# A change to a kernel

A Trainium2 kernel in raw Bass. Each change is traced through the code before it is run; then its result is given, and at the end why.

## The inputs

From the reference program:

~~~python
D_MODEL = 1024
BATCH = 1
SEQ = 512
DEPTH = 1
MEM_LEN = 256
CONV_WIDTH = D_MODEL // 2
CONV_K = 3
ATT_HEADS = 8
HEAD_DIM = 64
ATT_WIDTH = ATT_HEADS * HEAD_DIM
KV_GROUPS = 2
Q_PER_KV = ATT_HEADS // KV_GROUPS
KV_WIDTH = KV_GROUPS * HEAD_DIM
MIX_WIDTH = CONV_WIDTH + ATT_WIDTH
CMP_BLOCK = 32
CMP_STRIDE = 16
CMP_HIDDEN = 256
SLC_BLOCK = 64
N_SELECT = 16
WINDOW = 512
Q_BLOCK = 128
ROPE_THETA = 10000.0
X_HEADS = 4
X_HEAD_DIM = D_MODEL // X_HEADS
D_FF = -(-8 * D_MODEL // (3 * 256)) * 256
EPS = 1e-6
FORCE = 1e4
W_IN_COLS = 3 * CONV_WIDTH + ATT_WIDTH + 6 * KV_WIDTH + 3 * ATT_HEADS
GRID_W = 64
MEM_TOKENS = 256
MLSTM_HEADS = 4
MLSTM_QK_DIM = 64
MLSTM_V_DIM = 128
MLSTM_CHUNK = 64
MLSTM_CONV = 5
NA_HEADS = 8
NA_HEAD_DIM = 32
NA_WIN_ROWS = 8
NA_WIN_COLS = 16
MEM_HEADS = 4
MEM_HEAD_DIM = 64
N_BRANCH = 3
D_FF_2 = 4 * D_MODEL
MLSTM_QK_W = MLSTM_HEADS * MLSTM_QK_DIM
MLSTM_V_W = MLSTM_HEADS * MLSTM_V_DIM
NA_W = NA_HEADS * NA_HEAD_DIM
def setup_inputs(seed=0):
    out = dict(first_inputs(seed))
    for name, value in second_inputs(seed + 1).items():
        if name != "x":
            out[name + "_2"] = value
    return out
def setup_inputs(seed=0):
    import zlib
    import numpy as np
    out = dict(_drawn_inputs(seed))
    spreads = {}
    factors = {'pe_kc': 4.69,
     'conv_b_2': 8.0,
     'b_igate_2': 40.398,
     'g_mlstm_2': 3.849,
     'g_na_q_2': 8.0,
     'g_na_k_2': 8.0,
     'rpb_2': 48.682,
     'g_mem_2': 8.0,
     'g_mem_q_2': 8.0,
     'g_mem_k_2': 8.0}
    for name, (base, spread) in spreads.items():
        noise = np.random.default_rng([zlib.crc32(name.encode()), seed]).standard_normal(out[name].shape)
        drawn = base * np.exp(spread * noise) if base else spread * noise
        out[name] = __import__('jax').numpy.asarray(drawn.astype(out[name].dtype))
    for name, factor in factors.items():
        out[name] = (out[name] * factor).astype(out[name].dtype)
    return out
~~~

## The kernel

This version passes the check below. Parts that the changes do not touch are left out, as marked.

~~~python
from contextlib import ExitStack
import numpy as np
import concourse.bass as bass
from concourse import mybir
F32 = mybir.dt.float32
F32R = mybir.dt.float32r
I32 = mybir.dt.int32
ALU = mybir.AluOpType
ACT = mybir.ActivationFunctionType
X = mybir.AxisListType.X
P = 128
D, S, MEM = 1024, 512, 256
KT, ST, MT = D // P, S // P, MEM // P
EPS = 1e-6
HD = 64
GROUPS, PER_GROUP = 2, 4
CMP, CSTRIDE = 32, 16
NCMP = (S - CMP) // CSTRIDE + 1
# ... lines 19 to 22 left out
NEG = -1e30
# ... lines 24 to 26 left out
RAW, HL = 3, 2
NH, ND = 8, 32
GW = 64
NWIN = 16
ROFF, COFF = 15, 31
LH, LQ, LV = 4, 64, 128
MH, MD = 4, 64
# ... lines 34 to 42 left out
class Chunk:
    def __init__(self, group, srcs, kts, cols, split=True):
        self.group, self.srcs, self.kts, self.cols, self.split = group, srcs, kts, cols, split
        self.tiles = []
class Group:
    def __init__(self, name, mode, readers):
        self.name, self.mode, self.readers = name, mode, readers
        self.chunks, self.tiles = [], []
class Plan:
# ... lines 52 to 61 stand in the diff
            self.rank[r] += 1
            ranks[r] = self.rank[r]
        self.tiles.append((bank, before, ranks))
        self.bank_owner[bank] = n
        g.tiles.append(n)
        return n
    def chunk(self, g, c):
        c.n = len(self.chunks)
        self.chunks.append(c)
        g.chunks.append(c)
    def group(self, name, mode, readers):
        g = self.groups[name] = Group(name, mode, readers)
        return g
    def columns(self, name, w, cols, readers="A"):
        g = self.group(name, "T", readers)
        for c0 in cols:
            c = Chunk(g, [(0, 8, 0, 256, w[:, c0:c0 + 256])], list(range(8)), 256)
            for m in range(2):
                c.tiles.append((self.tile(g), True, True, m, list(range(8))))
            self.chunk(g, c)
    def rows(self, name, w, c0, halves, ntok, readers="A", k0=0, kts=8):
# ... lines 83 to 94 left out
def make_plan(a):
# ... lines 96 to 109 left out
        tiles = [p.tile(g), p.tile(g)]
# ... lines 111 to 121 left out
    for s, (k0, n) in enumerate(((0, 8), (8, 8), (16, 6))):
        g = p.group(f"gu{s}", "T", "A")
        for k in range(k0, k0 + n):
# ... lines 125 to 130 left out
            c.tiles.append((p.tile(g), True, True, 1, list(range(8))))
            p.chunk(g, c)
        p.rows(f"down{s}", a["w_down"], 0, 2, 4, k0=k0, kts=n, readers="A" if s == 0 else "V")
    w2 = a["w_in_2"]
    g = p.group("if", "I", "A")
    c = Chunk(g, [(0, 8, 0, 16, w2[:, 1536:1552])], list(range(8)), 128)
    c.tiles.append((p.tile(g), True, True, 0, list(range(8))))
    p.chunk(g, c)
    p.columns("qk2", w2, [0, 256])
    p.rows("memkv", a["w_mem_kv_2"], 0, 1, 2)
    p.rows("v2", w2, 512, 1, 4)
# ... lines 142 to 155 stand in the diff
                      (6, 8, 0, 256, a["w_proj_mem_2"][:, cs])], list(range(8)), 256)
        for m in range(2):
            for ks in ([0, 1, 2, 3], [4, 5], [6, 7]):
                c.tiles.append((p.tile(g), True, True, m, ks))
        p.chunk(g, c)
# ... lines 161 to 166 left out
        c.ends = c.tiles[-1][2]
# ... lines 168 to 174 left out
    def tell(self, ins, sem):
        self.count[sem.name] = self.count.get(sem.name, 0) + 1
        ins.then_inc(sem, 1)
        self.eng.wait_ge(sem, self.count[sem.name])
# ... lines 179 to 182 left out
    for phase, ntok, banks, kt0, gain in (
            ("x", ST, 2, 0, COL["norm_mix_pre"]), ("mem", MT, 2, 0, COL["norm_mem"]),
            ("att", ST, 1, 4, COL["norm_attn_out"]), ("hx", ST, 2, 0, COL["norm_x_pre"]),
            ("hf", ST, 2, 0, COL["norm_ffn_pre"]), ("h2", ST, 2, 0, COL["g_mix_2"]),
            ("mem2", MT, 2, 0, COL["g_mem_2"]), ("hm", ST, 1, 0, COL["g_mlstm_2"]),
            ("hna", ST, 1, 4, None), ("h4", ST, 2, 0, COL["g_ffn_2"])):
# ... lines 189 to 192 left out
def program(nc, a, out):
    plan = make_plan(a)
    G = plan.groups
    NT = norm_tiles()
# ... lines 197 to 199 left out
    with ExitStack() as ctx:
        def sb(name, shape, dt=F32):
            return ctx.enter_context(nc.sbuf_tensor(name, shape, dt))
        def sem(name):
            return ctx.enter_context(nc.semaphore(name))
        h = sb("h", [P, ST, D])
        xTh, xTl = sb("xT_high", [P, KT, S], F32R), sb("xT_low", [P, KT, S], F32R)
# ... lines 207 to 209 left out
        qbuf = sb("qbuf", [P, 2, S])
# ... lines 211 to 227 left out
        def at(name, off, shape, dt=F32):
            size = 4
            for n in shape[1:]:
                size *= n
            assert off + size <= arena_bytes, name
            return nc.alloc_sbuf_tensor_at(name, shape, dt, offset=arena_at + off)
# ... lines 234 to 275 left out
        navq = at("navq", 16448, [P, ST, S])
# ... lines 277 to 280 left out
        hna = at("hna", 51264, [P, ST, NH * ND])
        gate_rows = at("gate_rows", 43072, [36, 6, S])
        mem_nat2 = at("mem_nat2", 55360, [P, MT, D])
        qkT = at("qkT", 55360, [P, 4, S])
        qkc = at("qkc", 63552, [P, 4, S + 4])
# ... lines 286 to 297 stand in the diff
        mem_gain = share2[:, 0:512].rearrange("p (h d) -> p h d", d=MD)
# ... lines 299 to 304 stand in the diff
        dense_done, dense_a, dense_v = sem("dense_done"), sem("dense_evac_act"), sem("dense_evac_dve")
# ... lines 306 to 308 left out
        bias_in = [sem("bias_in0"), sem("bias_in1")]
        pad_in, gain2_in, ifb_in = sem("pad_in"), sem("gain2_in"), sem("gate_bias_in")
# ... lines 311 to 337 left out
        l_bc, l_bcin, l_scores, l_shift, l_exp, l_mul, l_mask, l_out, l_used = (
            sem("l_bc"), sem("l_bc_in"), sem("l_scores"), sem("l_shift"), sem("l_exp"), sem("l_mul"),
            sem("l_mask"), sem("l_out"), sem("l_used"))
        b_masked, a_scores, a_taken, a_max, a_exp, a_tr, a_pta, a_ptv, a_out = (
# ... lines 342 to 347 stand in the diff
        y_q, y_hi, y_lo, out_done = sem("y_q"), sem("y_hi"), sem("y_lo"), sem("out_done")
        block = ctx.enter_context(nc.Block())
        def evacuated(eng, n):
            for r, rank in plan.tiles[n][2].items():
                eng.wait_ge({"A": dense_a, "V": dense_v, "H": hid_q}[r], rank)
        def tile_bank(n):
            return bank[plan.tiles[n][0]]
        def used(eng, c):
            if c.ends:
                eng.wait_ge(dense_done, c.tiles[-1][0] + 1)
            else:
# ... lines 359 to 364 stand in the diff
        def _(sp):
            xv = a["x"].rearrange("(j p) d -> p j d", p=P)
            sp.dma_start(h[:, :, :], xv).then_inc(x_in, 16)
            r = 0
            for name, n in VECS:
# ... lines 370 to 372 left out
                sp.dma_start(rows_in[r:r + n, :], src).then_inc(rows_in_s, 16)
                r += n
            sp.wait_ge(pad_zero, 1)
            for o in (0, 64 + NH * ROFF * COFF):
                sp.dma_start(rpb_pad[0:1, o:o + 64], rpb_zero[0:1, :]).then_inc(pad_in, 16)
            sp.dma_start(rpb_pad[0:1, 64:64 + NH * ROFF * COFF],
                         a["rpb_2"].rearrange("h r c -> (h r c)").rearrange("(o n) -> o n", o=1)).then_inc(pad_in, 16)
            ps = a["positions"]
            sp.wait_ge(const_ready, 1)
            for j in range(ST):
                sp.dma_start(posi[:, j:j + 1], bass.AP(ps.tensor, j * P, [[1, P], [1, 1]])).then_inc(pos_in, 16)
            sp.dma_start(posi[0:NCMP, 4:5], bass.AP(ps.tensor, CMP - 1, [[CSTRIDE, NCMP], [1, 1]]),
                         allow_slow_non_contiguous=True).then_inc(pos_in, 16)
            for i, n in enumerate(("pe_kc", "pe_vc")):
                for g in range(2):
                    sp.dma_start(pe_in[:, i, g, :], a[n]).then_inc(pe_in_s, 16)
            for t, n in ((w2k, "w2_kc"), (w2v, "w2_vc")):
                sp.dma_start(t[:, :, :], a[n].rearrange("(m p) d -> p m d", p=P)).then_inc(w2_in, 16)
            before = {
                "cmp_kc": lambda: late_mem(),
                "kx": lambda: post_gain("norm_mix_post", None),
# ... lines 394 to 400 stand in the diff
                sp.dma_start(mem_nat[:, :, :], a["mem"].rearrange("(j p) d -> p j d", p=P)).then_inc(mem_in, 16)
            def post_gain(name, after):
                if after:
                    sp.wait_ge(h_ready, after[1])
                sp.dma_start(gpost[:, :], a[name].rearrange("(o d) -> o d", o=1).broadcast_to([P, D]))\
                    .then_inc(gpost_in, 16)
            def second_block_loads():
                sp.wait_ge(h_ready, 12)
                sp.dma_start(mem_nat2[:, :, :], a["mem_2"].rearrange("(j p) d -> p j d", p=P)).then_inc(mem2_in, 16)
# ... lines 410 to 414 left out
                for i, n in enumerate(("g_mem_q_2", "g_mem_k_2")):
                    sp.dma_start(mem_gain[:, 4 * i:4 * i + 4, :], bass.AP(a[n].tensor, 0, [[0, P], [0, 4], [1, MD]]))\
                        .then_inc(gain2_in, 16)
                for i, n in enumerate(("b_igate_2", "b_fgate_2")):
# ... lines 419 to 434 stand in the diff
                if c.n >= RAW:
                    old = plan.chunks[c.n - RAW]
                    if old.split:
                        sp.wait_ge(wh_done, split_rank[old.n])
                        sp.wait_ge(wl_done, split_rank[old.n])
# ... lines 440 to 442 left out
                for k0, k1, c0, c1, src in c.srcs:
                    width = c.cols if c.group.mode != "I" else 16
                    dst = slot[:, 0:len(c.kts) * width].rearrange("p (k n) -> p k n", n=width)
                    sp.dma_start(dst[:, k0:k1, c0:c1], src.rearrange("(k p) n -> p k n", p=P))\
                        .then_inc(raw_in[c.n % RAW], 16)
            ov = out.rearrange("(j p) d -> p j d", p=P)
            for half in range(2):
                for j in range(ST):
                    evacuated(sp, G["dn3"].tiles[4 * half + j])
                    cs = slice(512 * half, 512 * half + 512)
                    sp.dma_start(ov[:, j, cs], h[:, j, cs]).then_inc(out_done, 16)
            sp.wait_ge(out_done, 16 * 8)
        loaded = {}
# ... lines 456 to 470 left out
        def _(pool):
# ... lines 472 to 497 left out
            def low_parts(upto):
                while done[0] < len(splits) and splits[done[0]].n <= upto:
                    c = splits[done[0]]
                    done[0] += 1
                    if c.group.mode == "I":
                        r = (split_rank[c.n] - 1) % HL
                        used(pool, splits[done[0] - 1 - HL])
                        own.link(pool.tensor_copy(wh[:, r, 0:8 * P], bc(small[:, 94:95], [P, 8 * P])))
                        own.tell(pool.tensor_copy(wl[:, r, 0:8 * P], bc(small[:, 94:95], [P, 8 * P])), spread_zero)
                    pool.wait_ge(wh_done, split_rank[c.n])
                    own.tell(pool.tensor_tensor(split_slot(c, wl), split_slot(c, raw), split_slot(c, wh).bitcast(F32),
                                                ALU.subtract), wl_done)
# ... lines 510 to 513 left out
            low_parts(G["if"].chunks[-1].n)
            pool.wait_ge(h_ready, 12)
            own.link(pool.memset(qkc[:, :, 0:2], 0.0))
            own.tell(pool.memset(qkc[:, :, S + 2:S + 4], 0.0), b2_const)
            low_parts(G["memkv"].chunks[-1].n)
            group_used(pool, "memkv")
            own.tell(pool.memset(vext[:, :, :, LV:LV + 1], 1.0), b2_const)
            low_parts(G["navq"].chunks[-1].n)
            for it in range(2 * LH):
                d = it // LH
                off = 0
                for si in range(ST):
                    pool.wait_ge(l_mul, ST * it + si + 1)
                    n = (ST - si) * P if d == 0 else (si + 1) * P
                    dg = off if d == 0 else off + si * P
                    blk = decay[:, it % 2, dg:dg + P]
                    own.tell(pool.affine_select(out=blk, in_=blk, compare_op=ALU.is_ge, fill=0.0, base=0,
                                                pattern=[[1 if d == 0 else -1, P]],
                                                channel_multiplier=-1 if d == 0 else 1), l_mask)
                    off += n
            for hd in range(NH):
# ... lines 535 to 541 stand in the diff
                                                pattern=[[0, ROFF], [1, GW - NWIN]], channel_multiplier=1))
                    own.tell(pool.affine_select(out=hi, in_=hi, compare_op=ALU.is_ge, fill=NEG,
                                                base=NWIN // 2 - 1 - NWIN + GW - 1,
                                                pattern=[[0, ROFF], [-1, GW - NWIN]], channel_multiplier=-1), b_masked)
            low_parts(len(plan.chunks))
        STATS = [("x", j) for j in range(4)] + [("mem", j) for j in range(2)] + [("att", j) for j in range(4)]
        for ph, nx in (("yo", "hx"), ("yx", "hf"), ("yf", "h2")):
            for j in range(4):
                STATS += [(ph, j), (nx, j)]
# ... lines 551 to 557 stand in the diff
            blocks = 2 if phase == "hna" else 4
            return t[:, kt0 + 4 * b:kt0 + 4 * b + blocks, j * P:(j + 1) * P], blocks
        ITEMS = [(qt, g, t) for qt in range(ST) for g in range(GROUPS) for t in range(PER_GROUP)]
# ... lines 561 to 564 left out
        def _(act):
            own = Own(act, act_chain)
            done = [0]
            def high(upto):
                while done[0] < len(splits) and splits[done[0]].n <= upto:
                    r = done[0]
                    c = splits[r]
                    done[0] += 1
                    act.wait_ge(raw_in[c.n % RAW], loaded[c.n])
                    if r >= HL:
                        used(act, splits[r - HL])
                    if c.group.mode == "I":
                        act.wait_ge(spread_zero, 1)
                    own.tell(act.copy(split_slot(c, wh), split_slot(c, raw)), wh_done)
# ... lines 579 to 598 left out
            def evac(group, write, between=None):
                g = G[group]
                for c in g.chunks:
                    high(c.n + 1)
                    for n, first, last, m, ks in c.tiles:
                        if last and "A" in plan.tiles[n][2]:
                            act.wait_ge(dense_done, n + 1)
                            write(g.tiles.index(n), tile_bank(n))
                    if between:
                        between(c)
# ... lines 609 to 675 left out
            def post(group, yname, hname, src_ready, filler=None):
                g = G[group]
                last = g.tiles[-4:]
                for c in g.chunks:
                    high(c.n + 1)
                    for n, first, lastc, j, ks in c.tiles:
# ... lines 682 to 684 left out
                        if "A" in plan.tiles[n][2]:
                            act.wait_ge(dense_done, n + 1)
# ... lines 687 to 701 left out
                hi(ntile["hx", 0])
                hi(ntile["hx", 1])
                evac("vx", lambda t, src: own.tell(
                    act.copy(vx[:, t % 2, 512 * (t // 2):512 * (t // 2) + 512], src[:, :]), dense_a))
                hi(ntile["hx", 2])
                hi(ntile["hx", 3])
# ... lines 708 to 734 left out
            for s in range(3):
                for c in G[f"gu{s}"].chunks:
                    high(c.n + 1)
                    n = c.tiles[0][0]
                    act.wait_ge(dense_done, n + 1)
# ... lines 740 to 780 left out
            def n_root(t):
                act.wait_ge(n_raw, t + 1)
                w = 16 if t < 4 else 4
                own.tell(act.activation(small[:, 16:16 + w], small[:, 16:16 + w], ACT.Sqrt, bias=eps_col[:, 0:1],
                                        scale=1.0 / (ND if t < 4 else MD)), n_norm)
            evac("naqk", naqk_out)
# ... lines 787 to 792 stand in the diff
                if it >= 2:
                    act.wait_ge(l_shift, ST * (it - 1))
                own.tell(act.copy(maxb[:, it % 2, :], bank[4][:, :]), l_bcin)
                for si in range(ST):
# ... lines 797 to 805 stand in the diff
                if s >= 1 and (s - 1) % 2 == 0:
                    i = s - 1
                    act.wait_ge(a_tr, i + 1)
                    if i >= 2:
# ... lines 810 to 815 stand in the diff
                                        scale=1.0 / LV), n_norm)
# ... lines 817 to 821 left out
            def m_pt(hd):
                act.wait_ge(m_tr, ST * (hd + 1))
                if hd:
                    act.wait_ge(m_out, hd)
                own.tell(act.copy(mprobT[:, 0, :], TB[0][:, :]), m_pta)
            for it in range(MH * ST):
# ... lines 828 to 830 left out
                own.tell(act.activation(mprob[:, it % 2, :], SB[it % 2][:, 0:MEM], ACT.Exp,
                                        bias=small[:, it % 2:it % 2 + 1],
# ... lines 833 to 852 stand in the diff
                evacuated(act, G["out2"].tiles[4 + j])
                stat(("h4", j), h[:, j, :], D)
                if j:
                    hi(ntile["h4", j - 1])
            hi(ntile["h4", 3])
            for s in range(4):
                for c in G[f"up{s}"].chunks:
                    high(c.n + 1)
                    for n, *_ in c.tiles:
                        act.wait_ge(dense_done, n + 1)
# ... lines 863 to 873 left out
        def _(dve):
# ... lines 875 to 911 left out
            def tile_in(name, t):
                n = G[name].tiles[t]
                dve.wait_ge(dense_done, n + 1)
# ... lines 915 to 1158 left out
            for s in range(3):
                for c in G[f"gu{s}"].chunks:
                    evacuated(dve, c.tiles[0][0])
                    n = c.tiles[1][0]
                    dve.wait_ge(dense_done, n + 1)
# ... lines 1164 to 1222 left out
                    evacuated(dve, G["navq"].tiles[t - 4])
# ... lines 1224 to 1241 left out
            def head_copy(t):
                dve.wait_ge(n_tr, t + 1)
                dst, j, n = (naT, t, 4) if t < 4 else (qmT, t - 4, 2) if t < 8 else (kmT, t - 8, 2)
# ... lines 1245 to 1253 left out
                    head_copy(t - 1)
            head_copy(9)
# ... lines 1256 to 1263 stand in the diff
                    own.link(dve.tensor_copy(tmp[:, 2 * b:2 * b + 2], lo[b][:, 0:2 * (LV + 1)].rearrange(
                        "p (t v) -> p t v", t=2)[:, :, LV]))
# ... lines 1266 to 1298 left out
            for s in range(NH * ST + 1):
                if s < NH * ST:
                    hd, qt = s // ST, s % ST
                    dve.wait_ge(b_masked, 2 * (hd + 1))
                    dve.wait_ge(a_scores, s + 1)
                    if s >= 2:
# ... lines 1305 to 1311 stand in the diff
                    i = s - 1
                    dve.wait_ge(a_tr, i + 1)
                    if i >= 2:
                        dve.wait_ge(a_out, i - 1)
                    own.tell(dve.tensor_copy(nprobT[:, 1, :, ::-1], TB[1][:, :].rearrange("p (k q) -> p k q", k=ST)),
                             a_ptv)
            for j in range(ST):
                i = ntile["hm", j]
                y = hsum[:, j, :]
                v = lambda z: z.rearrange("p (h d) -> p h d", h=LH)
# ... lines 1322 to 1341 left out
            attention(m_scores, m_max, m_exp, m_norm, m_tr, m_ptv, (m_out, 1), mprob, mprobT, 1.0, MH * ST,
                      lambda hd: None)
            for t in range(2):
# ... lines 1345 to 1364 stand in the diff
                y = h[:, j, 512 * half:512 * half + 512]
                own.tell(dve.tensor_tensor(y, y, src[:, :], ALU.add), dense_v)
            for t in range(4):
                onto_h("out2", t)
# ... lines 1369 to 1384 left out
        def _(pe):
# ... lines 1386 to 1389 left out
            def turn(phase, j):
# ... lines 1391 to 1398 left out
            def three(ps, ah, al, bh, bl, first, last):
                pe.matmul(ps, ah, bh, start=first, stop=False)
# ... lines 1401 to 1420 stand in the diff
                        if g.mode == "G":
                            for j in range(ST):
                                for k in range(8):
                                    js = slice(j * P, (j + 1) * P)
                                    mm = three(ps[:, j * 24:(j + 1) * 24], xh[:, k, js], xl[:, k, js], ch[:, k, :],
                                               cl[:, k, :], k == 0, k == 7)
                        elif g.mode == "C":
                            f = xh
                            for k, i in enumerate(ks):
                                mm = pe.matmul(ps[:, 0:GROUPS * NCMP], craw[:, k, m * P:(m + 1) * P], f[:, i, :],
                                               start=first and k == 0, stop=last and k == len(ks) - 1)
                        elif g.mode == "N":
                            for q, k in enumerate(ks):
                                js = slice(m * P, (m + 1) * P)
                                mm = three(ps[:, :], xh[:, k, js], xl[:, k, js], ch[:, q, :], cl[:, q, :],
                                           first and q == 0, last and q == len(ks) - 1)
                        else:
                            for q, k in enumerate(ks):
# ... lines 1439 to 1447 stand in the diff
            def low_all(phase):
                turned_ready(phase, ST if phase not in ("mem", "mem2") else MT)
# ... lines 1450 to 1453 left out
            for i in range(2):
                mm = pe.transpose(SB[1][:, P + CMP * i:P + CMP * (i + 1)], pe_in[:, i, :, :].rearrange(
                    "p g d -> p (g d)"), ident[0:CMP, 0:CMP])
            mm.then_inc(vec_tr, 1)
# ... lines 1458 to 1483 left out
            mm.then_inc(conv_ss, 1)
# ... lines 1485 to 1497 left out
            mm.then_inc(cmp_kv, 1)
# ... lines 1499 to 1502 left out
            for c in range(ST):
                if c:
                    pe.wait_ge(c_shift, c)
                for g in range(GROUPS):
# ... lines 1507 to 1511 left out
                    mm.then_inc(c_scores, 1)
# ... lines 1513 to 1518 left out
                mm.then_inc(c_tr, 1)
# ... lines 1520 to 1525 left out
                mm.then_inc(c_out, 1)
# ... lines 1527 to 1571 left out
            for it in range(XH * ST + 2):
                if it < XH * ST:
# ... lines 1574 to 1579 left out
                    mm.then_inc(x_scores, 1)
                if 1 <= it <= XH * ST:
# ... lines 1582 to 1589 left out
                    mm.then_inc(x_tr, 1)
                if it % 4 == 1 and it > 1:
# ... lines 1592 to 1594 left out
                    for dt in range(2):
# ... lines 1596 to 1601 left out
                        mm.then_inc(x_out, 1)
# ... lines 1603 to 1628 left out
            mm.then_inc(gr_tr, 1)
# ... lines 1630 to 1645 left out
            for n in G["navq"].tiles:
                evacuated(pe, n)
            for it in range(2 * LH + 1):
                if it < 2 * LH:
# ... lines 1650 to 1655 left out
                    ps = slice(LQ * (hd % 2), LQ * (hd % 2) + LQ)
                    for si in range(ST):
                        off, n, t0 = span(d, si)
                        k = ST * it + si
                        if k >= 2:
# ... lines 1661 to 1673 stand in the diff
                            off, n, t0 = span(d, si)
                            q0 = off + tt * P - t0
                            mm = pe.matmul(pair[tt // 2][:, (tt % 2) * (LV + 1):(tt % 2 + 1) * (LV + 1)],
                                           decay[:, i % 2, q0:q0 + P], vext[:, si, hd, :],
                                           start=si == keys[0], stop=si == keys[-1])
                    mm.then_inc(l_out, 1)
            pe.wait_ge(l_used, 2 * LH)
            for s in range(NH * ST + 2):
                if s < NH * ST:
                    hd, qt = s // ST, s % ST
                    if s >= 2:
                        pe.wait_ge(a_taken, s - 1)
# ... lines 1686 to 1691 stand in the diff
                    if i >= 2:
                        pe.wait_ge((a_pta, a_ptv)[i % 2], i // 2)
                    transpose_blocks(TB[i % 2], nprob[:, i % 2, :], ST).then_inc(a_tr, 1)
                if s >= 2:
                    i = s - 2
                    hd, qt = i // ST, i % ST
                    pe.wait_ge((a_pta, a_ptv)[i % 2], i // 2 + 1)
                    o = (qt % 2) * 256 + hd * ND
                    for k in range(ST):
                        mm = pe.matmul(bank[2 + qt // 2][:, o:o + ND], nprobT[:, i % 2, k, :],
                                       navq[:, k, hd * ND:(hd + 1) * ND], start=k == 0, stop=k == ST - 1)
                    mm.then_inc(a_out, 1)
            pe.wait_ge(a_exp, NH * ST)
# ... lines 1705 to 1711 left out
            for it in range(MH * ST + 2):
                if it < MH * ST:
                    hd, qt = it // ST, it % ST
                    if it >= 2:
                        pe.wait_ge(m_exp, it - 1)
# ... lines 1717 to 1722 stand in the diff
                    pe.wait_ge(m_norm, i + 1)
                    if qt == 0 and hd:
                        pe.wait_ge(m_pta, hd)
                        pe.wait_ge(m_ptv, hd)
                    for k in range(2):
                        mm = pe.transpose(TB[k][:, qt * P:(qt + 1) * P], mprob[:, i % 2, k * P:(k + 1) * P], ident[:, :])
                    mm.then_inc(m_tr, 1)
                if it % 4 == 1 and it > 1:
# ... lines 1731 to 1733 left out
                    for k in range(2):
                        o = 256 + hd * MD
                        ps = slice(MD * (hd % 2), MD * (hd % 2) + MD)
                        mm = pe.matmul(bank[2 + hd // 2][ps, :], memkv[:, k, o:o + MD], mprobT[:, k, :],
                                       start=k == 0, stop=k == 1)
# ... lines 1739 to 1745 stand in the diff
            for j in range(ST):
                turn("h4", j)
            low_all("h4")
            for s in range(4):
                dense(f"up{s}", xTh, xTl)
# ... lines 1751 to 1774 left out
~~~

## The check

Each version is built for the chip and then run in the instruction-level simulator with its race detector on. The run must end, and the outputs must be finite and agree with the reference within bounds. A version can fail by a data race, a semaphore race, a deadlock, NaN or inf, wrong values, a read of memory that it has not written, or a refusal by the build. The simulator fills memory that was never written with NaN and refuses most reads of bytes that still belong to an earlier tile.

## Change 1, to the kernel above

~~~diff
--- before.py
+++ after.py
@@ -52,10 +52,12 @@
     def __init__(self):
         self.groups, self.chunks, self.tiles = {}, [], []
         self.bank_owner = {}
+        self.banks, self.turn = (0, 1, 2, 3), 0
         self.rank = {"A": 0, "V": 0, "H": 0}
     def tile(self, g):
         n = len(self.tiles)
-        bank = n % 4
+        bank = self.banks[self.turn % len(self.banks)]
+        self.turn += 1
         before = self.bank_owner.get(bank)
         ranks = {}
         for r in g.readers:
@@ -142,14 +144,10 @@
     p.rows("o2", w2, 1024, 1, 4)
     p.rows("naqk", w2, 1552, 1, 4)
     p.rows("navq", w2, 2064, 1, 4)
+    p.banks = (0, 1)
+    p.columns("gate2", w2, [2576 + b * D + cp * 256 for cp in range(4) for b in range(3)])
+    p.banks = (0, 1, 2, 3)
     for cp in range(4):
-        g = p.group(f"gate2_{cp}", "T", "A")
-        for b in range(3):
-            c0 = 2576 + b * D + cp * 256
-            c = Chunk(g, [(0, 8, 0, 256, w2[:, c0:c0 + 256])], list(range(8)), 256)
-            for m in range(2):
-                c.tiles.append((p.tile(g), True, True, m, list(range(8))))
-            p.chunk(g, c)
         g = p.group(f"proj2_{cp}", "T", "V")
         cs = slice(cp * 256, cp * 256 + 256)
         c = Chunk(g, [(0, 4, 0, 256, a["w_proj_mlstm_2"][:, cs]), (4, 6, 0, 256, a["w_proj_na_2"][:, cs]),
@@ -286,12 +284,12 @@
         mem2Th, mem2Tl = at("mem2T_high", 0, [P, KT, MEM], F32R), at("mem2T_low", 8192, [P, KT, MEM], F32R)
         decay = at("decay", 63552, [P, 2, 1280])
         maxb = at("maxb", 73792, [P, 2, S])
-        bias2 = at("bias2", 0, [P, 2, 16, GW])
+        bias2 = at("bias_even", 51264, [P, 16, GW]), at("bias_odd", 0, [P, 16, GW])
         nprob, nprobT = at("nprob", 63552, [P, 2, S]), at("nprobT", 67648, [P, 2, ST, P])
         mprob, mprobT = at("mprob", 63552, [P, 2, MEM]), at("mprobT", 65600, [P, MT, S])
         hmTh, hmTl = at("hmT_high", 0, [P, KT, S], F32R), at("hmT_low", 16448, [P, KT, S], F32R)
         yTh, yTl = at("yT_high", 32832, [P, KT, S], F32R), at("yT_low", 49216, [P, KT, S], F32R)
-        sg = at("sg", 65600, [P, 3, 2, S])
+        sg = at("sg", 65600, [P, 2, 3, S])
         causal = share
         na_gain = share[:, :].rearrange("p (h d) -> p h d", d=ND)
         gpost = share2
@@ -299,6 +297,7 @@
         neg_max = share2[0:36, 512:1024]
         bank = [ctx.enter_context(nc.psum_tensor(f"bank{i}", [P, S], F32)) for i in range(8)]
         TB, SB = (bank[4], bank[5]), (bank[6], bank[7])
+        gate_dram = nc.dram_tensor("gate_dram", [8, 3, P, S], F32, kind="Internal").ap()
         rpb_pad = nc.dram_tensor("rpb_pad", [1, 64 + NH * ROFF * COFF + 64], F32, kind="Internal").ap()
         raw_in = [sem(f"raw_in{i}") for i in range(RAW)]
         wh_done, wl_done, chunk_used = sem("wh_done"), sem("wl_done"), sem("chunk_used")
@@ -342,6 +341,8 @@
             sem("b_masked"), sem("a_scores"), sem("a_taken"), sem("a_max"), sem("a_exp"), sem("a_tr"),
             sem("a_pt_act"), sem("a_pt_dve"), sem("a_out"))
         a_den = sem("a_den")
+        spill_out, gate_in, gate_ready = (
+            [sem("spill_even"), sem("spill_odd")], [sem("gate_in_0"), sem("gate_in_1")], sem("gate_ready"))
         m_scores, m_max, m_exp, m_norm, m_tr, m_pta, m_ptv, m_out, m_hi, m_lo = (
             sem("m_scores"), sem("m_max"), sem("m_exp"), sem("m_norm"), sem("m_tr"), sem("m_pt_act"),
             sem("m_pt_dve"), sem("m_out"), sem("m_hi"), sem("m_lo"))
@@ -359,6 +360,10 @@
                 eng.wait_ge(chunk_used, c.rank)
         def group_used(eng, name):
             used(eng, G[name].chunks[-1])
+        gate_fill = [(c, k) for c in G["gate2"].chunks for k in range(2)]
+        fill_mlstm = {it: it for it in range(2 * LH)}
+        fill_na = {s: 8 + i for i, s in enumerate([s for s in range(NH * ST) if s % 8 in (0, 3, 6)])}
+        fill_mem = {4 * i + 1: 20 + i for i in range(4)}
         def bc(ap, shape):
             return ap.broadcast_to(shape)
         @block.sync
@@ -394,7 +399,7 @@
                 "ox": lambda: post_gain("norm_x_post", ("h", 4)),
                 "gu2": lambda: post_gain("norm_ffn_post", ("h", 8)),
                 "qk2": lambda: second_block_loads(),
-                "proj2_0": lambda: window_bias(),
+                "out2": lambda: gates_back(),
             }
             def late_mem():
                 sp.wait_ge(qkT_ready, 8)
@@ -419,16 +424,14 @@
                     for d in range(2):
                         sp.dma_start(small[32 * d:32 * d + 4, 88 + i:89 + i], a[n][d, :].rearrange("(h o) -> h o", o=1))\
                             .then_inc(ifb_in, 16)
-            def window_bias():
-                sp.wait_ge(pad_in, 48)
-                sp.wait_ge(l_used, 2 * LH)
-                for hd in range(NH):
-                    if hd >= 2:
-                        sp.wait_ge(a_taken, ST * (hd - 1))
-                    src = bass.AP(rpb_pad.tensor, 64 + hd * ROFF * COFF + NWIN - GW, [[1, GW], [COFF, ROFF], [1, GW]])
-                    for rr in range(2):
-                        sp.dma_start(bias2[64 - 64 * rr:P - 64 * rr, hd % 2, rr:rr + ROFF, :], src)\
-                            .then_inc(bias_in[hd % 2], 16)
+            def gates_back():
+                for e in range(2):
+                    sp.wait_ge(spill_out[e], 16 * 12)
+                for i in range(8):
+                    if i >= 2:
+                        sp.wait_ge(y_q, i - 1)
+                    sp.dma_start(sg[:, i % 2, :, :], gate_dram[i, :, :, :].rearrange("b p s -> p b s"))\
+                        .then_inc(gate_in[i % 2], 16)
             for c in plan.chunks:
                 if c is c.group.chunks[0] and c.group.name in before:
                     before[c.group.name]()
@@ -535,7 +538,7 @@
                 pool.wait_ge(bias_in[hd % 2], 32 * (hd // 2 + 1))
                 for rr in range(2):
                     ps = slice(64 - 64 * rr, P - 64 * rr)
-                    t = bias2[ps, hd % 2, rr:rr + ROFF, :]
+                    t = bias2[hd % 2][ps, rr:rr + ROFF, :]
                     lo, hi = t[:, :, 0:GW - NWIN], t[:, :, NWIN:GW]
                     own.link(pool.affine_select(out=lo, in_=lo, compare_op=ALU.is_ge, fill=NEG,
                                                 base=NWIN // 2 - (GW - 1),
@@ -551,7 +554,7 @@
         STATS += [("mem2", j) for j in range(2)] + [("h4", j) for j in range(4)]
         SOURCES = {"x": h, "hx": h, "hf": h, "h2": h, "h4": h, "mem": mem_nat, "mem2": mem_nat2, "att": yatt}
         TURNED = {"mem": (memTh, memTl), "mem2": (mem2Th, mem2Tl), "hm": (hmTh, hmTl), "hna": (hmTh, hmTl)}
-        FREE = {"hx": "out", "hf": "ox", "h2": "gu2", "mem2": "down2", "h4": "gate2_3"}
+        FREE = {"hx": "out", "hf": "ox", "h2": "gu2", "mem2": "down2", "h4": "gate2"}
         def turned(i, b, low):
             phase, j, banks, first, kt0, gain = NT[i]
             t = TURNED.get(phase, (xTh, xTl))[low]
@@ -787,6 +790,23 @@
             evac("navq", lambda t, src: own.tell(act.copy(navq[:, t, :], src[:, :]), dense_a))
             for t in range(4, 10):
                 n_root(t)
+            def window_bias(hd):
+                src = bass.AP(rpb_pad.tensor, 64 + hd * ROFF * COFF + NWIN - GW, [[1, GW], [COFF, ROFF], [1, GW]])
+                for rr in range(2):
+                    act.dma_start(bias2[hd % 2][64 - 64 * rr:P - 64 * rr, rr:rr + ROFF, :], src)\
+                        .then_inc(bias_in[hd % 2], 16)
+            def fill(e):
+                c, k = gate_fill[e]
+                if k == 0:
+                    high(c.n + 1)
+                n = c.tiles[k][0]
+                act.wait_ge(dense_done, n + 1)
+                if e >= 2:
+                    act.wait_ge(spill_out[e % 2], 16 * (e // 2))
+                own.tell(act.copy(qbuf[:, e % 2, :], tile_bank(n)[:, :]), dense_a)
+                act.dma_start(gate_dram[2 * (e // 6) + k, (e % 6) // 2, :, :], qbuf[:, e % 2, :])\
+                    .then_inc(spill_out[e % 2], 16)
+            act.wait_ge(pad_in, 48)
             for it in range(2 * LH):
                 d = it // LH
                 act.wait_ge(l_bc, it + 1)
@@ -797,9 +817,17 @@
                     off, n, t0 = span(d, si)
                     act.wait_ge(l_shift, ST * it + si + 1)
                     own.tell(act.activation(decay[:, it % 2, off:off + n], decay[:, it % 2, off:off + n], ACT.Exp), l_exp)
+                if it == LH:
+                    window_bias(0)
+                fill(fill_mlstm[it])
             for s in range(NH * ST + 1):
+                if s == 0:
+                    act.wait_ge(l_used, 2 * LH)
+                    window_bias(1)
                 if s < NH * ST:
                     act.wait_ge(a_max, s + 1)
+                    if s % ST == 0 and ST <= s < NH * ST - ST:
+                        window_bias(s // ST + 1)
                     own.tell(act.activation(nprob[:, s % 2, :], nprob[:, s % 2, :], ACT.Exp,
                                             bias=small[:, s % 2:s % 2 + 1],
                                             accum_out=small[:, 32 + s:33 + s]), a_exp)
@@ -810,6 +838,8 @@
                         act.wait_ge(a_out, i - 1)
                     own.tell(act.copy(nprobT[:, i % 2, :, ::-1], TB[i % 2][:, :].rearrange("p (k q) -> p k q", k=ST)),
                              a_pta)
+                if s in fill_na:
+                    fill(fill_na[s])
             for j in range(ST):
                 act.wait_ge(n_raw, 10 + j + 1)
                 own.tell(act.activation(small[:, 16:20], small[:, 16:20], ACT.Sqrt, bias=eps_col[:, 0:1],
@@ -833,20 +863,21 @@
                                         accum_out=small[:, 2 + it % 2:3 + it % 2]), m_exp)
                 if it % 4 == 0 and it:
                     m_pt(it // 4 - 1)
+                if it in fill_mem:
+                    fill(fill_mem[it])
             m_pt(MH - 1)
             for t in range(2):
                 act.wait_ge(m_out, 2 * t + 2)
                 own.tell(act.copy(hmTh[:, 6 + t, :], bank[2 + t][:, :]), m_hi)
-            for cp in range(4):
-                def gate_out(t, src, cp=cp):
-                    if cp:
-                        act.wait_ge(y_q, 2 * cp)
-                    own.tell(act.activation(sg[:, t // 2, t % 2, :], src[:, :], ACT.Sigmoid), dense_a)
-                evac(f"gate2_{cp}", gate_out)
-                high(G[f"proj2_{cp}"].chunks[-1].n + 1)
-                for m in range(2):
-                    act.wait_ge(y_q, 2 * cp + m + 1)
-                    own.tell(act.copy(yTh[:, 2 * cp + m, :], qbuf[:, m, :]), y_hi)
+            for i in range(8):
+                high(G[f"proj2_{i // 2}"].chunks[-1].n + i % 2)
+                act.wait_ge(gate_in[i % 2], 16 * (i // 2 + 1))
+                own.tell(act.activation(sg[:, i % 2, :, :], sg[:, i % 2, :, :], ACT.Sigmoid), gate_ready)
+                if i:
+                    act.wait_ge(y_q, i)
+                    own.tell(act.copy(yTh[:, i - 1, :], qbuf[:, (i - 1) % 2, :]), y_hi)
+            act.wait_ge(y_q, 8)
+            own.tell(act.copy(yTh[:, 7, :], qbuf[:, 1, :]), y_hi)
             for c in G["out2"].chunks:
                 high(c.n + 1)
             for j in range(ST):
@@ -1256,8 +1287,6 @@
             def l_result(it):
                 d, hd = it // LH, it % LH
                 lo = bank[2], bank[3]
-                if it % 2:
-                    lo = bank[0], bank[1]
                 dve.wait_ge(l_out, it + 1)
                 den, tmp = small[:, 52:56], small[:, 56:60]
                 for b in range(2):
@@ -1305,7 +1334,7 @@
                         dve.wait_ge(a_tr, s - 1)
                     own.tell(dve.tensor_tensor_reduce(
                         out=nprob[:, s % 2, :], in0=SB[s % 2][:, :],
-                        in1=bias2[:, hd % 2, 7 - 2 * qt:15 - 2 * qt, :].rearrange("p k c -> p (k c)"), scale=1.0,
+                        in1=bias2[hd % 2][:, 7 - 2 * qt:15 - 2 * qt, :].rearrange("p k c -> p (k c)"), scale=1.0,
                         scalar=-3e38, op0=ALU.add, op1=ALU.max, accum_out=small[:, 4:5]), a_taken)
                     own.tell(dve.tensor_scalar(small[:, s % 2:s % 2 + 1], small[:, 4:5], -1.0, None, ALU.mult), a_max)
                 if s >= 1 and (s - 1) % 2 == 1:
@@ -1345,20 +1374,22 @@
                 dve.wait_ge(m_hi, t + 1)
                 own.tell(dve.tensor_tensor(hmTl[:, 6 + t, :], bank[2 + t][:, :], hmTh[:, 6 + t, :].bitcast(F32),
                                            ALU.subtract), m_lo)
+            def y_low(i):
+                dve.wait_ge(y_hi, i + 1)
+                own.tell(dve.tensor_tensor(yTl[:, i, :], qbuf[:, i % 2, :], yTh[:, i, :].bitcast(F32), ALU.subtract),
+                         y_lo)
             for cp in range(4):
-                g = G[f"proj2_{cp}"]
                 for m in range(2):
+                    dve.wait_ge(gate_ready, 2 * cp + m + 1)
                     for b in range(3):
-                        evacuated(dve, G[f"gate2_{cp}"].tiles[2 * b + m])
                         src = tile_in(f"proj2_{cp}", 3 * m + b)
                         dst = qbuf[:, m, :] if b == 0 else stage[:, 0, (b - 1) * S:b * S]
-                        own.tell(dve.tensor_tensor(dst, sg[:, b, m, :], src[:, :], ALU.mult), dense_v)
+                        own.tell(dve.tensor_tensor(dst, sg[:, m, b, :], src[:, :], ALU.mult), dense_v)
                     own.link(dve.tensor_tensor(qbuf[:, m, :], qbuf[:, m, :], stage[:, 0, 0:S], ALU.add))
                     own.tell(dve.tensor_tensor(qbuf[:, m, :], qbuf[:, m, :], stage[:, 0, S:2 * S], ALU.add), y_q)
-                for m in range(2):
-                    dve.wait_ge(y_hi, 2 * cp + m + 1)
-                    own.tell(dve.tensor_tensor(yTl[:, 2 * cp + m, :], qbuf[:, m, :],
-                                               yTh[:, 2 * cp + m, :].bitcast(F32), ALU.subtract), y_lo)
+                    if 2 * cp + m:
+                        y_low(2 * cp + m - 1)
+            y_low(7)
             def onto_h(name, t):
                 half, j = t // 4, t % 4
                 src = tile_in(name, t)
@@ -1401,20 +1432,25 @@
                 pe.matmul(ps, ah, bl, start=False, stop=False)
                 return pe.matmul(ps, al, bh, start=False, stop=last)
             def dense(name, xh, xl, ntok=S):
-                g = G[name]
-                for c in g.chunks:
-                    if c.split:
+                for c in G[name].chunks:
+                    for k in range(len(c.tiles)):
+                        product(c, k, xh, xl, ntok)
+            def product(c, k_tile, xh, xl, ntok=S):
+                if True:
+                    g = c.group
+                    if k_tile == 0 and c.split:
                         pe.wait_ge(wh_done, split_rank[c.n])
                         pe.wait_ge(wl_done, split_rank[c.n])
+                    elif k_tile == 0:
+                        pe.wait_ge(raw_in[c.n % RAW], loaded[c.n])
+                    if c.split:
                         r = (split_rank[c.n] - 1) % HL
                         width = len(c.kts) * c.cols
                         ch = wh[:, r, 0:width].rearrange("p (k n) -> p k n", k=len(c.kts))
                         cl = wl[:, r, 0:width].rearrange("p (k n) -> p k n", k=len(c.kts))
                     else:
-                        pe.wait_ge(raw_in[c.n % RAW], loaded[c.n])
                         craw = raw[:, c.n % RAW, :].rearrange("p (i n) -> p i n", n=CHID)
-                    mm = None
-                    for n, first, last, m, ks in c.tiles:
+                    for n, first, last, m, ks in c.tiles[k_tile:k_tile + 1]:
                         if first and plan.tiles[n][1] is not None:
                             evacuated(pe, plan.tiles[n][1])
                         ps = tile_bank(n)
@@ -1439,9 +1475,10 @@
                                 cs = slice(m * P, (m + 1) * P)
                                 mm = three(ps[:, 0:ntok], ch[:, k, cs], cl[:, k, cs], xh[:, k, 0:ntok],
                                            xl[:, k, 0:ntok], q == 0, q == len(ks) - 1)
-                        if last and n != c.tiles[-1][0]:
+                        if last:
                             mm.then_inc(dense_done, 1)
-                    mm.then_inc(dense_done if c.ends else chunk_used, 1)
+                        elif k_tile == len(c.tiles) - 1:
+                            mm.then_inc(chunk_used, 1)
             def turned_ready(phase, ntok):
                 i = ntile[phase, ntok - 1]
                 pe.wait_ge(lo_done, NT[i][3] + NT[i][2])
@@ -1661,13 +1698,15 @@
                             pe.wait_ge(l_mul, k - 1)
                         pe.matmul(SB[k % 2][:, 0:n], qkT[ps, 2 + hd // 2, si * P:(si + 1) * P],
                                   qkT[ps, hd // 2, t0:t0 + n], start=True, stop=True).then_inc(l_scores, 1)
+                if it in fill_mlstm:
+                    product(*gate_fill[fill_mlstm[it]], xTh, xTl)
                 if it:
                     i = it - 1
                     d, hd = i // LH, i % LH
                     pe.wait_ge(l_mask, ST * (i + 1))
-                    if i >= 2:
-                        pe.wait_ge(l_used, i - 1)
-                    pair = (bank[2], bank[3]) if i % 2 == 0 else (bank[0], bank[1])
+                    if i:
+                        pe.wait_ge(l_used, i)
+                    pair = bank[2], bank[3]
                     for tt in range(ST):
                         keys = list(range(tt + 1)) if d == 0 else list(range(tt, ST))
                         for si in keys:
@@ -1686,6 +1725,8 @@
                     ps = slice(ND * (hd % 4), ND * (hd % 4) + ND)
                     pe.matmul(SB[s % 2][:, :], naT[ps, hd // 4, qt * P:(qt + 1) * P], naT[ps, 2 + hd // 4, :],
                               start=True, stop=True).then_inc(a_scores, 1)
+                if s in fill_na:
+                    product(*gate_fill[fill_na[s]], xTh, xTl)
                 if 1 <= s <= NH * ST:
                     i = s - 1
                     pe.wait_ge(a_exp, i + 1)
@@ -1717,6 +1758,8 @@
                     ps = slice(MD * (hd % 2), MD * (hd % 2) + MD)
                     pe.matmul(SB[it % 2][:, 0:MEM], qmT[ps, hd // 2, qt * P:(qt + 1) * P], kmT[ps, hd // 2, :],
                               start=True, stop=True).then_inc(m_scores, 1)
+                if it in fill_mem:
+                    product(*gate_fill[fill_mem[it]], xTh, xTl)
                 if 1 <= it <= MH * ST:
                     i = it - 1
                     hd, qt = i // ST, i % ST
@@ -1739,7 +1782,6 @@
                     mm.then_inc(m_out, 1)
             pe.wait_ge(m_lo, 2)
             for cp in range(4):
-                dense(f"gate2_{cp}", xTh, xTl)
                 dense(f"proj2_{cp}", hmTh, hmTl)
             pe.wait_ge(y_lo, 8)
             dense("out2", yTh, yTl)
~~~

### Trace

1. The diff, hunk by hunk.
 - Plan: the bank now comes from `self.banks[self.turn % len(self.banks)]`.
 - make_plan: the four `gate2_{cp}` groups become one `gate2` group of 12 chunks and 24 tiles in banks 0 and 1, ahead of every `proj2_*`.
 - Arena: `bias2` splits into 51264 and 0, and `sg` becomes [P,2,3,S] at 65600.
 - New names: DRAM `gate_dram`; semaphores `spill_out`, `gate_in`, `gate_ready`; the maps `gate_fill`, `fill_mlstm`, `fill_na`, `fill_mem`.
 - SP: `window_bias` goes, and `gates_back` runs before `out2`.
 - Pool: only the `bias2` indexing changes.
 - `FREE["h4"]` becomes `gate2`.
 - ACT: `window_bias` DMAs, `fill`, and sigmoids on reloaded gates.
 - DVE: one l_out bank pair, new `sg` indices, `y_low`.
 - PE: `dense` is split into `product`, called inside the three attention loops. The l_out pair is banks 2 and 3, with wait `l_used, i`.

2. Bank rotation. While `banks` has four entries, `turn` equals n, so earlier tiles keep n % 4. The 24 gate tiles leave turn % 4 unchanged. Mid-attention, banks 2 and 3 carry l_out, NA and memory outputs, 4 to 7 the rest, and 0 and 1 the gates. The l_out pair waits `l_used, i` before it = i+1 writes, so one pair suffices. It was free of navq by `evacuated(pe, n)`. This closes.

3. Fill order. `fill_mlstm` gives e = 0..7. `fill_na` has s = 0,3,6,8,11,14,16,19,22,24,27,30, giving e = 8..19. `fill_mem` has it = 1,5,9,13, giving e = 20..23. PE and ACT use the same order, so `dense_done` and `dense_a` ranks are monotone. Each `spill_out` parity gets 12 increments of 16, and `gates_back` waits for 192. The counts agree.

4. Who splits the gate weights before PE consumes them? `product` with `k_tile == 0` and `c.split` does `pe.wait_ge(wh_done, split_rank[c.n])` and `pe.wait_ge(wl_done, split_rank[c.n])`. `columns` builds `Chunk(...)` with the default `split=True`, so both waits apply to the first gate chunk, c0, which is planned straight after navq.
 The high part: `evac("navq", ...)` calls `high(c.n + 1)`, which reaches c0. That wait is met.
 The low part: `wl_done` is told in Pool's `low_parts`, through a running count in order of chunk.

5. Pool's program order. The printed lines run on without a gap from `low_parts(G["if"].chunks[-1].n)` to `low_parts(len(plan.chunks))`, with the seven lines under `for hd in range(NH):` in the diff. The order is `low_parts(G["navq"].chunks[-1].n)`, then 8 × 4 mask steps each with `pool.wait_ge(l_mul, ST * it + si + 1)`, then the eight bias heads with `bias_in`, then `low_parts(len(plan.chunks))`. The first low_parts stops at navq's last chunk number. c0's number is one higher, so its low part belongs to the final call. No low_parts call stands inside either loop, and no hunk adds one.

6. Run the first trip. PE at it = 0 issues the four `l_scores` products, k = 0..3, and then `if it in fill_mlstm:` takes `product(c0, 0)`. It waits for `wl_done` to reach c0's rank.
 Pool at it = 0 waits for l_mul 1..4. These can come from the four scores already issued, so l_mask reaches 4. Pool at it = 1, si = 0 waits for l_mul 5. That is the fifth step of the decay pipeline and needs the scores of it = 1, which PE issues only after its it = 0 product.
 PE waits for Pool's final low_parts, which stands behind Pool's wait for l_mul 5, which stands behind PE. This is a cycle.

7. Is there another way out? Could l_mul 5 come without the score? The DVE lines that raise `l_mul` are left out. Even if it did, Pool would next need all eight heads' bias. Head 1's load is issued by ACT after `act.wait_ge(l_used, 2 * LH)`, and l_used 8 needs all eight l_out increments from the same PE loop, still stopped at it = 0. ACT itself stops in `fill(0)` at `act.wait_ge(dense_done, n + 1)`. The cycle closes without relying on unseen l_mul lines.
 Could another engine raise wl_done? `own.tell` waits on its own engine's count of that semaphore, and Pool's list `splits` covers every chunk, so Pool is the only producer the printed code supports. In the old code the gate products came after the attention loops, when Pool had reached its final low_parts. Moving them forward removed that slack.

8. Remaining places: window bias. The reload at s = 4 for head 2 follows `a_max` 5, so DVE has finished head 0 at s = 3, and the buffer reuse is ordered. `bias_even` at 51264..55360 lies over gate_rows planes 4 and 5. The lines that use those planes are left out, so this stays open.

9. The reload of `sg`. `sg[:, 0]` covers 65600..71744, and `mprobT` covers 65600..69696. `gates_back` waits for the spills, the last of which is issued at memory trip it = 13. It has no wait on `m_out` or `m_lo`. SP can arrive there once proj2_0 is split, which `high(c.n + 1)` does at e = 22. ACT's `m_pt(3)` writes mprobT after the loop, and PE reads it at it = 17, so the first reload could collide with them. No wait of SP before the first reload covers this pair. This is a second fault, a race, but far behind the first trip of the mLSTM loop.

10. Weighing. The stop at mLSTM it = 0 holds on every schedule: PE waits for wl_done of a gate chunk whose low part Pool makes only after both masking loops, and those loops need PE. The mprobT and sg overlap would be met much later and is never reached. The forecast is a hang at the first interleaved gate product.

Verdict before the run: it deadlocks (chance of passing: 3 in 100).

### Result

The version deadlocked.

~~~text
DeadlockException: Deadlock detected!
simulate(): machine quiescent with 11 timeline(s) still parked — deadlock:
  Core 0: PE waits for PL, PL waits for DVE, DVE waits for ACT, ACT waits for PE.
  Core 0: PE is stuck at I-12992 (EventSemaphore, just before kernel.py:1431): wl_done (Sem104) is 79 and must be >= 80. PL I-1227 (TensorTensor, kernel.py:511) would add 1, but comes 128 instructions after I-1007, where PL is stuck; 51 more instructions would add to it.
  Core 0: PL is stuck at I-1007 (TensorScalarAffineSelect, kernel.py:533): l_mul (Sem208) is 4 and must be >= 5. DVE I-6297 (TensorScalarPtr, kernel.py:1323) would add 1, but comes 5 instructions after I-6287, where DVE is stuck; 27 more instructions would add to it.
  Core 0: DVE is stuck at I-6287 (TensorScalarPtr, kernel.py:1316): l_bc_in (Sem204) is 1 and must be >= 2. ACT I-2957 (TensorCopy, kernel.py:815) would add 1, but comes 2 instructions after I-2953, where ACT is stuck; 6 more instructions would add to it.
  Core 0: ACT is stuck at I-2953 (TensorCopy, kernel.py:8
~~~

## Trying a fix

Steps 5 and 6 found it: PE lacks `wl_done` 80 while Pool waits for `l_mul` 5; DVE needs `l_bc_in` 2, and ACT waits for PE. Each low part must precede its product. Step 9's `mprobT`/`sg` race is mended too; `m_lo` restores the old order.

~~~diff
--- before.py
+++ after.py
@@ -426,4 +426,5 @@
                             .then_inc(ifb_in, 16)
             def gates_back():
+                sp.wait_ge(m_lo, 2)
                 for e in range(2):
                     sp.wait_ge(spill_out[e], 16 * 12)
@@ -522,5 +523,5 @@
             group_used(pool, "memkv")
             own.tell(pool.memset(vext[:, :, :, LV:LV + 1], 1.0), b2_const)
-            low_parts(G["navq"].chunks[-1].n)
+            low_parts(G["gate2"].chunks[0].n)
             for it in range(2 * LH):
                 d = it // LH
@@ -535,4 +536,6 @@
                                                 channel_multiplier=-1 if d == 0 else 1), l_mask)
                     off += n
+                if it % 2 == 0:
+                    low_parts(G["gate2"].chunks[it // 2 + 1].n)
             for hd in range(NH):
                 pool.wait_ge(bias_in[hd % 2], 32 * (hd // 2 + 1))
@@ -547,4 +550,5 @@
                                                 base=NWIN // 2 - 1 - NWIN + GW - 1,
                                                 pattern=[[0, ROFF], [-1, GW - NWIN]], channel_multiplier=-1), b_masked)
+                low_parts(G["gate2"].chunks[hd + 4].n)
             low_parts(len(plan.chunks))
         STATS = [("x", j) for j in range(4)] + [("mem", j) for j in range(2)] + [("att", j) for j in range(4)]
~~~

Chunk 0 is split before the loop, chunks 1 to 4 after even mLSTM trips, and chunks 5 to 11 after the bias heads. ACT makes high parts 5 to 10 at s = 0, 6, 11, 16, 22 and 27, before heads 2 to 7 are needed at s = 8 to 28, so no new cycle is seen. The main risk is `bias_even` over `gate_rows` planes 4 and 5, whose uses are left out. Passing is more likely than not. Chance of passing: 74 in 100.

The patched version failed with a data race.

~~~text
RaceCondition: Single-core race (core 0)
WRITE(qbuf) without proper synchronization with prior op READ(qbuf) that updates spill_even to 160, but this WRITE only waited on spill_even >= 144. The prior op is SDMA packets on HWDGE queue of Activation (qActDynamicHW) engines 0,1,2,3,4,5,6,7,8,9,10,11,12,13,14,15 (#34 on engine 0).
Prior Instruction I-3348 : ACT DMACopy wait:S[dense_evac_act]>=129 out=[dt.float32@gate_dram_set+1179648:[[512, 128], [1, 512]]] in=[dt.float32@qbuf_set:[[1024, 128], [1, 512]]] queue=qActDynamicHW mode=Copy oob_is_err=True cce_op=AluOpType.bypass single_packet=False ant_dge_precooked=True  update:S[spill_even]+=16
[cut]
~~~

### A second try, on top of the first

The run went past the stop in the mLSTM loop, so the first cause is gone, and a hidden race shows. `spill_even` 160 belongs to the tenth even spill: e = 18, filled at s = 27, which reads `qbuf[:, 0, :]`. The offending write had waited only for 144. It is not `fill(20)`, whose `16 * (e // 2)` gives 160, nor `fill(19)`, which writes the other plane. The message is cut before naming it. Likely it is scratch use of `qbuf` in the left-out normalisation between the window and memory loops, on DVE or on ACT. The change made `qbuf` a spill buffer there. Both engines need all twenty earlier spills, ten of each parity, before that section.

~~~diff
--- before.py
+++ after.py
@@ -845,4 +845,6 @@
                 if s in fill_na:
                     fill(fill_na[s])
+            for e in range(2):
+                act.wait_ge(spill_out[e], 16 * 10)
             for j in range(ST):
                 act.wait_ge(n_raw, 10 + j + 1)
@@ -1349,4 +1351,6 @@
                     own.tell(dve.tensor_copy(nprobT[:, 1, :, ::-1], TB[1][:, :].rearrange("p (k q) -> p k q", k=ST)),
                              a_ptv)
+            for e in range(2):
+                dve.wait_ge(spill_out[e], 16 * 10)
             for j in range(ST):
                 i = ntile["hm", j]
~~~

The e = 18 and 19 spills finish before either engine can use `qbuf` as scratch. They depend on nothing that DVE does after its window loop, so no cycle arises. Each eleventh spill follows a wait for 160 on its own semaphore, so the new counts are ordered. The remaining risk is another `qbuf` use in left-out lines of the memory phase, where fills 20 to 23 run. Passing looks likely. Chance of passing: 77 in 100.

The patched version passed the check.

The run confirms both patches together; the patched version was not run on a chip. No run tested the `m_lo` wait or any other hunk alone. The early low parts and the spill waits cure the faults and keep the interleaving. That the `qbuf` writer is scratch use on DVE or ACT is a guess at left-out lines, so "Both engines need" is not shown: one wait may be spare. The waits give up overlap of spills 18 and 19 with that section.

## Why change 1 failed

The rule comes from the code: a wait cannot be met when its only increment stands behind a wait that needs the waiter. Before the change the gate products followed the attention loops, so Pool's final `low_parts` could run without them.

The race reported after the first patch has another rule. A DMA goes on reading its source after it is issued, and the Trainium skill's DMA page leaves its completion semaphore as what orders it. A compute engine's write to the source must therefore be ordered after the DMA's completion, here by the full count. `fill` keeps that rule for its own writes, but another write to the buffer did not. Before the change no printed DMA read `qbuf`.

A chip would hang too: the cycle lies in the kernel's own waits, and the Trainium skill's page on hangs names unsatisfiable semaphore waits as a cause.

The trace in hindsight. The forecast was right. Steps 5 and 6 decided it.

Step 6's reason, that l_mul 5 "needs the scores of it = 1", rests on left-out DVE lines. The reported link is `l_bc_in` through ACT, which step 7 touched by placing ACT in `fill(0)`. Step 7's "`splits` covers every chunk" also rests on a left-out definition, and is likely too wide: the printed `if c.split:` gives chunks with `split=False` no `wl_done` wait. The gate chunks are split, so the step's conclusion stands.

Step 9's numbers recount: 65600 to 71744 lies over mprobT's 65600 to 69696. The patched version orders the first reload after that use with `sp.wait_ge(m_lo, 2)`, since `m_lo` follows `m_hi`, which follows `m_out`. No run reported that race.

The trace followed the spills' own counts in step 3 but did not ask who else writes `qbuf`; the race there showed once the deadlock was gone. Step 8's doubt about gate_rows drew no report in the passing run, though the lines that use those planes stay unseen.

To carry over. When matmuls are moved into an earlier loop, find on each other engine the call that prepares their operands, and check that it does not stand behind a wait which needs that same loop to advance past those matmuls. When a buffer becomes the source of a DMA, check that every later write to it by a compute engine is ordered after that DMA's completion, as by a wait for the full count of its completion semaphore.
